# A change to a kernel

A Trainium2 kernel in raw Bass. Each change is traced through the code before it is run; then its result is given, and at the end why.

## The inputs

From the reference program:

~~~python
D_MODEL = 1024
BATCH = 1
SEQ = 1024
DEPTH = 2
DEC_BATCH = 8
DEC_SEQ = 16
PAST_LEN = 2048
CHUNK = 64
N_MIXERS = 2
N_CONV_LAYERS = (DEPTH + 1) // 2
N_HGRN_LAYERS = DEPTH // 2
CONV_K = 31
HG_HEADS = 8
HG_DK = D_MODEL // HG_HEADS
HG_DV = D_MODEL // HG_HEADS
HG_BLOCK = 16
D_FF = 2816
FFN_K = 3
EPS = 1e-6
kernel_name = 'hybrid_conformer_hgrn2_stream_step'
_drawn_inputs = setup_inputs
def setup_inputs(seed: int = 0) -> dict:
    key = jax.random.key(seed)
    ks = iter(jax.random.split(key, 32))
    def nrm(shape, scale):
        return jax.random.normal(next(ks), shape, jnp.float32) * scale
    D, F = D_MODEL, D_FF
    NC, NH = N_CONV_LAYERS, N_HGRN_LAYERS
    return {
        'x_prompt': nrm((BATCH, SEQ, D), 1.0),
        'x_sample': nrm((DEC_BATCH, DEC_SEQ, D), 1.0),
        'cache_conv': nrm((NC, DEC_BATCH, CONV_K - 1, D), 0.5),
        'state_hgrn': nrm((NH, DEC_BATCH, HG_HEADS, HG_DK, HG_DV), 0.5),
        'cache_ffn': nrm((DEPTH, DEC_BATCH, FFN_K - 1, 2 * F), 1.0),
        'norm_mix_w': 1.0 + nrm((DEPTH, D), 0.02),
        'norm_ffn_w': 1.0 + nrm((DEPTH, D), 0.02),
        'norm_final_w': 1.0 + nrm((D,), 0.02),
        'cv_w_pw1': nrm((NC, D, 2 * D), D ** -0.5),
        'cv_b_pw1': nrm((NC, 2 * D), 0.02),
        'cv_w_dw': nrm((NC, CONV_K, D), CONV_K ** -0.5),
        'cv_b_dw': nrm((NC, D), 0.02),
        'cv_ln_g': 1.0 + nrm((NC, D), 0.02),
        'cv_ln_b': nrm((NC, D), 0.02),
        'cv_w_pw2': nrm((NC, D, D), D ** -0.5),
        'cv_b_pw2': nrm((NC, D), 0.02),
        'hg_w_in': nrm((NH, D, 4 * D), D ** -0.5),
        'hg_lb_logits': nrm((NH, D), 0.5),
        'hg_norm_w': 1.0 + nrm((NH, D), 0.02),
        'hg_w_o': nrm((NH, D, D), D ** -0.5),
        'ff_w_up': nrm((DEPTH, D, 2 * F), D ** -0.5),
        'ff_b_up': nrm((DEPTH, 2 * F), 0.02),
        'ff_w_dw': nrm((DEPTH, FFN_K, 2 * F), FFN_K ** -0.5),
        'ff_b_dw': nrm((DEPTH, 2 * F), 0.02),
        'ff_w_down': nrm((DEPTH, F, D), F ** -0.5),
        'ff_b_down': nrm((DEPTH, D), 0.02),
    }
def setup_inputs(seed=0):
    import zlib
    import numpy as np
    out = dict(_drawn_inputs(seed))
    spreads = {}
    factors = {'norm_final_w': 8.2,
     'cv_ln_g': 2.974,
     'cv_ln_b': 3.327,
     'hg_norm_w': 22.359,
     'cv_b_pw2': 2.715,
     'ff_b_dw': 3.55,
     'ff_b_down': 2.781}
    for name, (base, spread) in spreads.items():
        noise = np.random.default_rng([zlib.crc32(name.encode()), seed]).standard_normal(out[name].shape)
        drawn = base * np.exp(spread * noise) if base else spread * noise
        out[name] = __import__('jax').numpy.asarray(drawn.astype(out[name].dtype))
    for name, factor in factors.items():
        out[name] = (out[name] * factor).astype(out[name].dtype)
    return out
~~~

## The kernel

This version passes the check below. Parts that the changes do not touch are left out, as marked.

~~~python
from contextlib import ExitStack
import concourse.bass as bass
from concourse import mybir
ALU = mybir.AluOpType
ACT = mybir.ActivationFunctionType
F32 = mybir.dt.float32
F32R = mybir.dt.float32r
U8 = mybir.dt.uint8
P = 128
D = 1024
SEQ = 1024
NB, NS = 8, 16
T = SEQ + NB * NS
# ... lines 14 to 17 left out
BLK = 32
# ... lines 19 to 30 left out
PCH = SEQ // P
# ... lines 32 to 77 left out
JOINED = (2, 4, 6)
A_CHUNKS = 5
WIDE = 6 * P // 4
# ... lines 81 to 94 left out
for _h in range(HEADS):
# ... lines 96 to 99 left out
    SMALLS += [(_n, _h) for _n in ("KT", "DS", "NS", "O")]
# ... lines 101 to 111 left out
NARROW = ("SUM", "J2B", "J4B", "J6B", "NS")
def small_place(what):
    return 1 if what in NARROW else 0
# ... lines 115 to 133 left out
def build(nc, d_w, d_x, d_par, d_taps, d_ffp, d_fhist, d_chist, d_state, d_const, d_mask,
          o_y, o_convp, o_convs, o_hgp, o_hgs, o_ffn):
    with ExitStack() as ctx:
# ... lines 137 to 173 left out
        GS = over("GS", XH_AT + GS_AT, [P, NB * NS])
        OPS = over("OPS", W_AT, [P, RING, 1024], F32R)
        RAW = [over("RAW0", XH_AT + RAW0_AT, [P, 2, 1024]), over("RAW1", X_AT + 4 * T, [P, 2, 1024])]
        U = over("U", XH_AT + U_AT, [P, 2, 2 + SEQ + NB * (2 + NS)])
        C = over("C", X_AT + KD * T - 2 * (SEQ + NB * (2 + NS)), [P, 2, SEQ + NB * (2 + NS)])
# ... lines 179 to 189 left out
        WH = sb("WH", [P, 2, 1024], F32R)
        WL = sb("WL", [P, 2, 1024], F32R)
        HGA = sb("HGA", [P, ARENA_F])
        at = [0]
        def cut(*shape, of=None):
# ... lines 195 to 204 left out
        GLUS = [cut(PW + NB * SW, of=HGA) for _ in range(3)]
        WT_FLAT = cut(4 * BLK * SW, of=HGA)
        WT = WT_FLAT.rearrange("p (g t i) -> p g t i", g=BLK, t=2)
        TAPS = cut(CONV_K, KD, of=HGA)
        squares_at = at[0]
        XT = [cut(BLK, COLS, of=HGA) for _ in range(2)]
        XT_LAST = [XT_END[:, t * BLK * COLS:(t + 1) * BLK * COLS].rearrange("p (g b) -> p g b", g=BLK) for t in range(2)]
        WT_LAST = WT_END[:].rearrange("p (g t i) -> p g t i", g=BLK, t=2)
        BT = cut(COLS, BLK, of=HGA)
        STMP = cut(NB, BLK, of=HGA)
        at[0] = squares_at
        CSQ = cut(3, T, of=HGA)
        CACC = WT_FLAT[:, 2 * BLK * SW:2 * BLK * SW + T]
        at[0] = 4 * T
        LSQ = cut(NCH * KD, CW, of=HGA)
# ... lines 220 to 223 left out
        EXT = 2 + SEQ + NB * (2 + NS)
# ... lines 225 to 240 left out
        QFS = [cut(T, of=HGA) for _ in range(2)]
        KRS = [cut(T, of=HGA) for _ in range(2)]
        FG = cut(T, of=HGA)
        TOT = cut(T, of=HGA)
        GATE = cut(T, of=HGA)
        VF_FLAT = cut(T, of=HGA)
        VF = VF_FLAT.rearrange("p (c t) -> p c t", c=TCH)
        VT = cut(TCH, P, of=HGA)
        KT = cut(TCH, P, of=HGA)
        SC = cut(TCH, P, of=HGA)
        OSQ = cut(TCH, P, of=HGA)
        SIN = cut(NB, P, of=HGA)
        ST = cut(PCH, P, of=HGA)
        VM = cut(NB, P, of=HGA)
        MASK = cut(LEVELS * P // 4, of=HGA).bitcast(U8).rearrange("p (l c) -> p l c", l=LEVELS)
# ... lines 256 to 354 left out
        def way_op(r):
# ... lines 356 to 358 left out
            else:
                of = WH if (slot - 2) % 4 < 2 else WL
                v = of[:, (slot - 2) // 4, slot % 2 * 512:(slot % 2 + 1) * 512]
# ... lines 362 to 387 left out
        BANKS = ctx.enter_context(nc.psum_tensor("BANKS", [P, 8, 512], F32))
# ... lines 389 to 408 left out
        def chunk(what, c):
            return small(what)[:, c * P:(c + 1) * P]
        def part_chunks(l, part):
            if part == "A":
                return 0, A_CHUNKS
            return A_CHUNKS, TCH if l < JOINED[1] else PCH
        def wide(h, part):
            if part == "A":
                return X[:, KD - 1, 0:A_CHUNKS * WIDE]
            home = X[:, KD - 2, :] if h < HEADS - 1 else QFS[h % 2 ^ 1]
            return home[:, 0:(TCH - A_CHUNKS) * WIDE]
        def joined_out(l, part, i, n=1):
            at = SMALL_AT[small_place(f"J{l}{part}")] + 2 * P * i
            return FLAT[:, at:at + 2 * P * n]
# ... lines 423 to 508 left out
        def third(k):
            return slice(k * CW, (k + 1) * CW)
# ... lines 511 to 540 left out
        def blocks(eng, c, quarters=range(4)):
            for q in quarters:
                own = slice(q * BLK, (q + 1) * BLK)
                for t in range(2):
                    taps = bass.AP(WPD.tensor, (c * P + q * BLK) * WPAD + (1 - t) * BLK,
                                   [[1, BLK], [WPAD, BLK], [1, BLK]])
                    if c < KD - 1:
                        eng.dma_start(WT[own, :, t, own], taps).then_inc(wt_in, 16)
                    else:
                        eng.dma_start(WT_LAST[own, :, t, own], taps).then_inc(last_in, 16)
        block = ctx.enter_context(nc.Block())
        @block.sync
        def _(sp):
# ... lines 554 to 561 left out
            def ffn(layer, u0):
# ... lines 563 to 573 left out
                def op_load(s):
                    out = OPS[:, RING_AT[s % RING], :].bitcast(F32)
                    loaded = next(of for of in op_in if s in of)
# ... lines 577 to 708 left out
            for m in range(KD):
                u, cols = U_WO + m, slice(m * P, (m + 1) * P)
# ... lines 711 to 716 left out
                if m == 2:
                    full_small(sp, "O", HEADS - 1)
# ... lines 719 to 937 left out
        def _(pe):
# ... lines 939 to 941 left out
            def product(n, parts, lows=None, hand_over=False, between=None):
                last = len(parts) - 1
                for k, (wh, wl, xh, xl) in enumerate(parts):
# ... lines 945 to 948 left out
                    for q, (w, x) in enumerate(((wh, xh), (wh, xl), (wl, xh))):
                        for c in range(NCH):
                            ins = nc.tensor.matmul(ps_bank(n, c), w, x[:, third(c)],
                                                   start=(k == 0 and q == 0), stop=(k == last and q == 2),
                                                   skip_group_check=between is not None)
# ... lines 954 to 972 left out
            def ffn(layer, t0, u0, m0, q0, last=None):
                def product_part(i, s, pairs):
                    r = PRODUCTS * (layer * UP_ROWS + i) + s
                    w, out = op(r), region(i, s)
                    for p in pairs:
# ... lines 978 to 980 left out
                        for q, (a, b) in enumerate(((0, 0), (0, 1), (1, 0))):
                            for c in range(2):
                                cols = slice(c * SUB, (c + 1) * SUB)
                                ins = nc.tensor.matmul(out[:, cols], w[:, a, p, :], x[:, b, cols],
                                                       start=s in OPENS and p == 0 and q == 0,
                                                       stop=p == PAIRS - 1 and q == 2, skip_group_check=True)
                    if p == PAIRS - 1:
                        ins.then_inc(up_done, 1)
                def ready(i, s):
# ... lines 990 to 992 left out
                    else:
                        loaded = next(of for of in op_in if s in of)
# ... lines 995 to 1044 left out
                def way_couple(q, n):
                    for s in range(PRODUCTS):
                        for ab in range(2):
# ... lines 1048 to 1063 left out
                            for p in range(2):
# ... lines 1065 to 1067 left out
                                for k, (a, b) in enumerate(((0, 0), (0, 1), (1, 0))):
                                    for c in range(2):
                                        cols = slice(c * SUB, (c + 1) * SUB)
                                        ins = nc.tensor.matmul(out[:, cols], w[:, a, p, :], x[:, b, cols],
                                                               start=s in OPENS and p == 0 and k == 0,
                                                               stop=p == 1 and k == 2, skip_group_check=True)
# ... lines 1074 to 1096 left out
            def convolved(c, g0=0, g1=BLK):
# ... lines 1098 to 1106 left out
                for g in range(g0, g1):
# ... lines 1108 to 1111 left out
                    for t in range(2):
                        blocks_of = xt[t][:, g, :].rearrange("p (r b) -> p r b", r=1).broadcast_to([P, times, COLS])
                        ins = nc.tensor.matmul(out, wt[:, g, t, :], blocks_of, start=t == 0, stop=t == 1,
                                               skip_group_check=True)
# ... lines 1116 to 1123 left out
            def mean(k, c):
# ... lines 1125 to 1129 left out
                ins = nc.tensor.matmul(ps_bank(T_MEAN, c), NEG_MEAN, (MSUM if k < EARLY else X[:, k, :])[:, third(c)],
                                       start=k < EARLY, stop=k == KD - 1, skip_group_check=True)
# ... lines 1132 to 1189 left out
            def variance(c):
                if c == 0:
                    free_slot(T_VAR)
                for p in range(KD // 2):
                    pe.wait_ge(pair_rdy, KD // 2 * c + p + 1)
                    for t in range(NCH):
                        ins = nc.tensor.matmul(ps_bank(T_VAR, c)[:, t * P:(t + 1) * P],
                                               LSQ[:, KD * c + 2 * p, t * P:(t + 1) * P], ONES,
                                               start=p == 0 and t == 0, stop=p == KD // 2 - 1 and t == NCH - 1,
                                               skip_group_check=True)
# ... lines 1200 to 1205 left out
                    ins = nc.tensor.matmul(MB[:, c % 2, t * P:(t + 1) * P], ONES,
                                           DIAG[:, c * CW + t * P:c * CW + (t + 1) * P], start=True, stop=True)
                ins.then_inc(spread_full, 1)
            variance(0)
            variance(1)
            spread_norm(0)
            variance(2)
            free_slot(T_PW2 + 1)
            idle_products(2, ps_bank(T_PW2 + 1, 2))
            spread_norm(1)
            idle_products(1, ps_bank(T_PW2 + 1, 2))
            spread_norm(2)
            idle_products(3, ps_bank(T_PW2 + 1, 2))
            pe.wait_ge(w_split, U_PW2 + 2)
            free_slot(T_PW2)
            def ln_row(j, c, k):
                s = (U_PW2 + j) % 2
                pe.wait_ge(ln_lo, KD * c + k + 1)
                wh, wl = WH[:, s, k * P:(k + 1) * P], WL[:, s, k * P:(k + 1) * P]
                for q, (w, x) in enumerate(((wh, XH), (wh, XL), (wl, XH))):
                    ins = nc.tensor.matmul(ps_bank(T_PW2 + j, c), w, x[:, k, third(c)],
                                           start=(k == 0 and q == 0), stop=(k == KD - 1 and q == 2),
                                           skip_group_check=True)
                return ins
            for c in range(NCH - 1):
                for k in range(KD):
                    for j in range(2):
                        ln_row(j, c, k)
            for j in range(2):
                for k in range(KD):
                    ins = ln_row(j, NCH - 1, k)
                ins.then_inc(ps_full, 1 if j else T_PW2 + 1 - pw1_tile("C", KD - 1))
            for m in range(2, KD):
                big(T_PW2 + m, U_PW2 + m, hand_over=m == KD - 1)
            ffn(0, T_F0, U_F0, M_F0, Q_F0)
            def part(what, h, k0, k1, lows=None):
                a = big_no(what, h)
                s = (U_HG + a) % 2
                if k0 == 0:
                    pe.wait_ge(w_split, U_HG + a + 1)
                    if (what, h) == ("F", 0):
                        emptied(pe, T_HG - 2)
                    elif (what, h) == ("Q", 0):
                        emptied(pe, T_HG - 1)
                for k in range(k0, k1):
                    if lows is not None:
                        pe.wait_ge(x_lo, lows + k + 1)
                    wh, wl = WH[:, s, k * P:(k + 1) * P], WL[:, s, k * P:(k + 1) * P]
                    for q, (w, x) in enumerate(((wh, XH), (wh, XL), (wl, XH))):
                        for c in range(NCH):
                            if k == 0 and q == 0 and a > 1:
                                if c < NCH - 1:
                                    pe.wait_ge(a_bank, (NCH - 1) * (a - 2) + c + 1)
                                else:
                                    pe.wait_ge(a_free, a)
                            ins = nc.tensor.matmul(big_place(what, h)[:, c, :], w, x[:, k, third(c)],
                                                   start=(k == 0 and q == 0), stop=(k == KD - 1 and q == 2),
                                                   skip_group_check=True)
                if k1 == KD:
                    ins.then_inc(a_full, 1)
            def first_values():
                a = big_no("V", 0)
                s = (U_HG + a) % 2
                pe.wait_ge(w_split, U_HG + a + 1)
                for c in range(NCH):
                    if c < NCH - 1:
                        pe.wait_ge(bank_read, c + 1)
                    else:
                        emptied_big(pe, "F", 0)
                    for k in range(KD):
                        wh, wl = WH[:, s, k * P:(k + 1) * P], WL[:, s, k * P:(k + 1) * P]
                        for q, (w, x) in enumerate(((wh, XH), (wh, XL), (wl, XH))):
                            ins = nc.tensor.matmul(big_place("V", 0)[:, c, :], w, x[:, k, third(c)],
                                                   start=(k == 0 and q == 0), stop=(k == KD - 1 and q == 2))
                ins.then_inc(a_full, 1)
            def take(what, h):
                n = small_rank(what, h)
                if n:
                    pe.wait_ge(s_free[small_place(what)], n)
                elif small_place(what):
# ... lines 1286 to 1291 stand in the diff
                elif h == 0:
                    emptied_big(pe, "V", h)
                pe.wait_ge(kq, h * (LEVELS + 1) + l + 1)
# ... lines 1295 to 1302 stand in the diff
                pe.wait_ge(kq, h * (LEVELS + 1) + 3 + n)
                pe.wait_ge(q_wide, 2 * len(JOINED) * h + n + 1)
                take(f"J{l}{part}", h)
# ... lines 1306 to 1317 stand in the diff
                take("VT", h)
                if h:
                    stream_sums()
                for c in range(TCH):
                    ins = nc.tensor.transpose(chunk("VT", c), VF[:, c, :], IDENT)
                ins.then_inc(s_full, 1)
            def stream_sums():
                nc.tensor.matmul(STREAM_SUMS, ONES, OSQ[:, PCH, :], start=True, stop=True)
            def keys(h):
                pe.wait_ge(kq, (h + 1) * (LEVELS + 1))
                take("KT", h)
                for c in range(TCH):
                    ins = nc.tensor.transpose(chunk("KT", c), KRS[h % 2][:, c * P:(c + 1) * P], IDENT)
                ins.then_inc(s_full, 1)
            def stream_states(h):
                emptied_small(pe, "KT", h)
                pe.wait_ge(vm_rdy, h + 1)
                take("NS", h)
                for b in range(0, NB, 4):
                    rows = slice(b * NS, (b + 4) * NS)
                    ins = nc.tensor.matmul(small("NS")[:, b * P:(b + 4) * P], KT[rows, PCH, :], VM[rows, b:b + 4, :],
                                           start=True, stop=True)
                ins.then_inc(s_full, 1)
            def state_steps(h):
                take("DS", h)
                for c in range(PCH):
                    ins = nc.tensor.matmul(chunk("DS", c), KT[:, c, :], VT[:, c, :], start=True, stop=True)
                ins.then_inc(s_full, 1)
            def outputs(h):
                emptied_small(pe, "DS", h)
                pe.wait_ge(state_in, 16 * (h + 1))
                take("O", h)
                q = QFS[h % 2]
                for c in range(TCH):
                    nc.tensor.matmul(chunk("O", c), VT[:, c, :], SC[:, c, :], start=True, stop=c in (0, PCH))
                    if 0 < c < PCH:
                        nc.tensor.matmul(chunk("O", c), ST[:, c - 1, :], q[:, c * P:(c + 1) * P],
# ... lines 1355 to 1362 stand in the diff
                take("SUM", h)
                if h == HEADS - 1:
                    emptied_small(pe, "O", h)
                    stream_sums()
                squares = OSQ.rearrange("p c t -> p (c t)")
                for a in range(0, SEQ, 512):
                    ins = nc.tensor.matmul(small("SUM")[:, a:a + 512], ONES, squares[:, a:a + 512], start=True, stop=True)
                ins.then_inc(s_full, 1)
            part("F", 0, 0, KD, lows=P_HG)
            part("Q", 0, 0, 5)
            stats(M_HG, Q_HG)
            part("Q", 0, 5, KD)
            first_values()
            scores(0, 0)
            part("G", 0, 0, 4)
            scores(1, 0)
            part("G", 0, 4, KD)
            for h in range(HEADS - 2):
                if h:
                    part("G", h, 0, 2)
                    sums(h - 1)
                    part("G", h, 2, 3)
                    scores(0, h)
                    part("G", h, 3, 5)
                    scores(1, h)
                    part("G", h, 5, KD)
                joined(2, "A", h)
                part("V", h + 1, 0, 1)
                joined(2, "B", h)
                part("V", h + 1, 1, 3)
                values(h)
                part("V", h + 1, 3, 6)
                joined(4, "A", h)
                part("V", h + 1, 6, KD)
                joined(4, "B", h)
                part("F", h + 1, 0, 6)
                joined(6, "A", h)
                part("F", h + 1, 6, KD)
                joined(6, "B", h)
                part("Q", h + 1, 0, 3)
                keys(h)
                part("Q", h + 1, 3, 5)
                state_steps(h)
                stream_states(h)
                part("Q", h + 1, 5, KD)
                outputs(h)
            h = HEADS - 2
            part("V", h + 1, 0, 2)
            sums(h - 1)
            part("V", h + 1, 2, 3)
            values(h)
            part("V", h + 1, 3, 4)
            scores(0, h)
            part("V", h + 1, 4, 6)
            scores(1, h)
            part("V", h + 1, 6, KD)
            joined(2, "A", h)
            part("F", h + 1, 0, 1)
            joined(2, "B", h)
            part("F", h + 1, 1, 4)
            joined(4, "A", h)
            part("F", h + 1, 4, 5)
            joined(4, "B", h)
            part("F", h + 1, 5, KD)
            joined(6, "A", h)
            part("Q", h + 1, 0, 1)
            joined(6, "B", h)
            part("Q", h + 1, 1, 4)
            keys(h)
            part("Q", h + 1, 4, 5)
            state_steps(h)
            stream_states(h)
            part("Q", h + 1, 5, KD)
            outputs(h)
            h = HEADS - 1
            part("G", h - 1, 0, 2)
            sums(h - 1)
            part("G", h - 1, 2, 3)
            scores(0, h)
            part("G", h - 1, 3, 5)
# ... lines 1443 to 1456 left out
            def first_out(k0, k1, highs=True, lows=True):
# ... lines 1458 to 1462 left out
                for k in range(k0, k1):
                    wh, wl = WH[:, s, k * P:(k + 1) * P], WL[:, s, k * P:(k + 1) * P]
                    if highs:
                        pe.wait_ge(x_hi, P_WO + k + 1)
                        for q, w in enumerate((wh, wl)):
                            for c in range(NCH):
                                nc.tensor.matmul(ps_bank(T_HG, c), w, XH[:, k, third(c)], start=(k == 0 and q == 0),
                                                 stop=False, skip_group_check=True)
                    if lows:
                        pe.wait_ge(x_lo, P_WO + k + 1)
                        for c in range(NCH):
                            ins = nc.tensor.matmul(ps_bank(T_HG, c), wh, XL[:, k, third(c)], start=False,
                                                   stop=k == KD - 1, skip_group_check=True)
# ... lines 1476 to 1488 left out
            def projected(m, k0, k1):
                u = U_WO + m
                s = u % 2
                if k0 == 0:
                    pe.wait_ge(w_split, u + 1)
                    if m == 1:
                        emptied_small(pe, "SUM", HEADS - 1)
                        emptied_small(pe, "O", HEADS - 1)
                    else:
                        free_slot(T_HG + m)
                for k in range(k0, k1):
# ... lines 1500 to 1502 left out
                    for q, (w, x) in enumerate(((wh, XH), (wh, XL), (wl, XH))):
                        for c in range(NCH):
                            ins = nc.tensor.matmul(ps_bank(T_HG + m, c), w, x[:, k, third(c)],
                                                   start=(k == 0 and q == 0), stop=(k == KD - 1 and q == 2),
                                                   skip_group_check=True)
# ... lines 1508 to 1511 left out
            def last_out():
                k, s = KD - 1, U_WO % 2
                wh, wl = WH[:, s, k * P:(k + 1) * P], WL[:, s, k * P:(k + 1) * P]
                for c in range(NCH):
                    pe.wait_ge(x_hi, P_WO + KD + c)
                    for w in (wh, wl):
                        nc.tensor.matmul(ps_bank(T_HG, c), w, XH[:, k, third(c)], start=False, stop=False,
                                         skip_group_check=True)
                    pe.wait_ge(x_lo, P_WO + KD + c)
                    ins = nc.tensor.matmul(ps_bank(T_HG, c), wh, XL[:, k, third(c)], start=False, stop=True,
                                           skip_group_check=True)
# ... lines 1523 to 1536 left out
            def fin_sum(c):
# ... lines 1538 to 1540 left out
                for squares in (ACC, SQ[:, 1, :]):
                    if squares is not ACC:
                        pe.wait_ge(last_sq, c + 1)
                    for t in range(NCH):
                        a = c * CW + t * P
                        ins = nc.tensor.matmul(MB[:, c % 2, t * P:(t + 1) * P], squares[:, a:a + P], ONES,
                                               start=squares is ACC and t == 0,
                                               stop=squares is not ACC and t == NCH - 1, skip_group_check=True)
# ... lines 1549 to 1571 left out
        def _(act):
# ... lines 1573 to 1611 left out
            def history_out(c):
                act.wait_ge(glu_done, c + 1)
                act.dma_start(o_convs[c], streams(c)[:, :, NS:NS + HIST]).then_inc(cache_out[c % 3], 16)
# ... lines 1615 to 1638 left out
            def new_streams(c):
                act.wait_ge(stmp_rdy, TOEPLITZ.index(c) + 1)
                A(X[:, c, SEQ:T].rearrange("p (b s) -> p b s", b=NB), STMP[:, :, 0:NS], ACT.Copy).then_inc(str_rdy, 1)
# ... lines 1642 to 1713 left out
            def ffn(layer, t0, m0, q0, gain, late):
# ... lines 1715 to 1823 left out
                def tap(i, half):
# ... lines 1825 to 1837 left out
                    ac.inc(A(UOUT[:, at, 2:].rearrange("p (b s) -> p b s", b=NB),
                             U[:, half, 2 + SEQ:].rearrange("p (b s) -> p b s", b=NB)[:, :, NS:NS + 2],
# ... lines 1840 to 1968 left out
            def load_state(h):
                act.dma_start(SIN, d_state[h]).then_inc(state_in, 16)
# ... lines 1971 to 1981 left out
            def stream_root():
                return A(OSQ[:, PCH, :], STREAM_SUMS, ACT.Sqrt, bias=EPSC, scale=1.0 / P)
# ... lines 1984 to 1992 left out
            def states_out(h):
                emptied_small(act, "DS", h)
                act.dma_start(o_hgp[h], ST[:, PCH - 1, :]).then_inc(state_out, 16)
                emptied_small(act, "NS", h)
                act.dma_start(o_hgs[h], VM).then_inc(state_out, 16)
            def output_of(h):
                full_small(act, "O", h)
                act.wait_ge(norm_rdy, h)
                A(flat(OSQ), small("O"), ACT.Square).then_inc(osq_rdy, 1)
                if h == 0:
                    act.wait_ge(kept, 16 * KD)
                A(X[:, h, :], small("O"), ACT.Copy).then_inc(s_free[small_place("O")], 1)
# ... lines 2005 to 2007 left out
            def widened(l, h):
                n = len(JOINED) * h + JOINED.index(l)
# ... lines 2010 to 2012 left out
                elif h == HEADS - 1:
                    emptied_small(act, "O", h - 1)
                m = 1 << (l - 1)
                for part in "AB":
                    c0, c1 = part_chunks(l, part)
                    q = QFS[h % 2][:, c0 * P:c1 * P].rearrange("p (g w) -> p g w", w=4 * m)[:, :, m:]
                    w = wide(h, part)[:, 0:(c1 - c0) * WIDE].rearrange("p (g w) -> p g w", w=6 * m)[:, :, 0:3 * m]
# ... lines 2020 to 2094 left out
        def _(dve):
# ... lines 2096 to 2101 left out
            for b in range(3):
                V.memset(GLUS[b][:, 0:HIST], 0.0)
                V.memset(GLUS[b][:, SEQ + HIST:PW], 0.0)
                dc.inc(V.memset(GLUS[b][:, PW:].rearrange("p (b s) -> p b s", b=NB)[:, :, HIST + NS:SW], 0.0))
# ... lines 2106 to 2153 left out
            def glu_of(c):
                xc, x_str, glu, g_str = glu_parts(c)
                g_new, s_new, n = glu[:, HIST:HIST + SEQ], g_str[:, :, HIST:HIST + NS], pw1_tile("V", c)
# ... lines 2157 to 2169 left out
            def taps(c, k0, k1):
# ... lines 2171 to 2174 left out
                for k in range(k0, k1):
                    w = TAPS[:, k, c:c + 1]
                    last = k == CONV_K - 1
                    for dst, sums, src in ((xc[:, 0:SEQ] if last else SUMS, SUMS, glu[:, k:k + SEQ]),
                                           (x_str, x_str, g_str[:, :, k:k + NS])):
# ... lines 2180 to 2586 left out
            def key(h):
                mine()
                V.tensor_scalar(KRS[h % 2], FG, -1.0, 1.0, ALU.mult, ALU.add).then_inc(kq, 1)
# ... lines 2590 to 2596 left out
            def pick(l, h):
                what = f"L{l}"
                n = TCH if l < STREAM_LEVELS else PCH
# ... lines 2600 to 2606 left out
            def own(h):
                full_small(dve, "L0", h)
                emptied_big(dve, "Q", h)
                V.tensor_tensor(QFS[h % 2], QFS[h % 2], FG, ALU.mult).then_inc(kq, 1)
                pick(0, h)
            def raised(l, h):
                w, m = (T if l < STREAM_LEVELS else SEQ), 1 << (l - 1)
                kr = KRS[h % 2][:, 0:w].rearrange("p (b h m) -> p b h m", h=2, m=m)
                qf = QFS[h % 2][:, 0:w].rearrange("p (b h m) -> p b h m", h=2, m=m)
# ... lines 2616 to 2622 left out
            def widened(l, h):
                m = 1 << (l - 1)
                a, w = tot[l - 1]
                dve.wait_ge(q_rdy, len(JOINED) * h + JOINED.index(l) + 1)
                if l == JOINED[0]:
                    if h == 0:
                        dve.wait_ge(kept, 16 * KD)
                    elif h == HEADS - 1:
                        emptied_small(dve, "O", h - 1)
                def of(part):
                    c0, c1 = part_chunks(l, part)
                    q = QFS[h % 2][:, c0 * P:c1 * P].rearrange("p (g f m) -> p g f m", f=4, m=m)
                    x = wide(h, part)[:, 0:(c1 - c0) * WIDE].rearrange("p (g f m) -> p g f m", f=6, m=m)
                    g = P // (4 * m)
                    d = TOT[:, a + 4 * g * c0:a + 4 * g * c1].rearrange("p (g f) -> p g f", f=4)
                    return q, x, d, g * (c1 - c0)
                for part in "AB":
                    q, x, d, n = of(part)
# ... lines 2641 to 2643 left out
                for i, part in enumerate("AB"):
                    q, x, d, n = of(part)
# ... lines 2646 to 2653 left out
            def joined_raised(l, h):
                full_small(dve, f"J{l}B", h)
                dc.inc(raised(l, h))
                if l < JOINED[-1]:
# ... lines 2658 to 2661 left out
            def picks(l, part, h):
                full_small(dve, f"J{l}{part}", h)
                m = 1 << (l - 1)
                c0, c1 = part_chunks(l, part)
                n = c1 - c0
                data = joined_out(l, part, 0, n).rearrange("p (c w) -> p c w", w=2 * P)[:, :, 0:WIDE].rearrange(
                    "p c (g f m) -> p c g f m", f=6, m=m)
                to = SC[:, c0:c1, :].rearrange("p c (g f m) -> p c g f m", f=4, m=m)
# ... lines 2670 to 2682 left out
                if (l, part) == (JOINED[1], "B"):
                    dc.inc(V.copy_predicated(SC[:, PCH, :], MASK[:, l, :], joined_out(l, part, n)[:, 0:P]))
# ... lines 2685 to 2695 left out
            def gated(h):
                emptied_small(dve, "O", h)
# ... lines 2698 to 2705 left out
            def stream_values(h):
# ... lines 2707 to 2709 left out
                V.tensor_tensor(VM, VT[:, PCH:PCH + 1, :].broadcast_to([P, NB, P]),
                                ROWM.rearrange("p (b a) -> p b a", a=1).broadcast_to([P, NB, P]), ALU.mult
                                ).then_inc(vm_rdy, 1)
            def states(h):
                full_small(dve, "DS", h)
                a, w = tot[LEVELS - 1]
                for c in range(PCH):
                    if c == 0:
                        ins = V.tensor_copy(ST[:, 0, :], chunk("DS", 0))
                    else:
                        mine()
                        ins = V.scalar_tensor_tensor(out=ST[:, c, :], in0=ST[:, c - 1, :],
                                                     scalar=TOT[:, a + c:a + c + 1], in1=chunk("DS", c),
                                                     op0=ALU.mult, op1=ALU.add)
                    if c < PCH - 1:
                        dc.inc(ins)
                ins.then_inc(s_free[small_place("DS")], 1)
            def stream_states(h):
                full_small(dve, "NS", h)
# ... lines 2729 to 2731 left out
                dc.inc(V.tensor_tensor(VM, SIN, decay.broadcast_to([P, NB, P]), ALU.mult))
                mine()
                vm = VM.rearrange("p b v -> p (b v)")
                V.tensor_tensor(vm, vm, small("NS"), ALU.add).then_inc(s_free[small_place("NS")], 1)
# ... lines 2736 to 2749 left out
            projected("Q", 0, QFS[0])
# ... lines 2751 to 2755 left out
            for h in range(HEADS):
# ... lines 2757 to 2762 left out
                own(h)
# ... lines 2764 to 2800 left out
                projected("Q", h + 1, QFS[(h + 1) % 2])
# ... lines 2802 to 2876 left out
def kernel(x_prompt, x_sample, cache_conv, state_hgrn, cache_ffn,
# ... lines 2878 to 2911 left out
    of = [dict(zip("QFVG", (w_in[k * HEADS + h] for k in range(4))),
               W=w_o[:, :, h, :].transpose(1, 0, 2).reshape(P, 1024)) for h in range(HEADS)]
    stream += [of[0]["F"], of[0]["Q"]]
    for h in range(HEADS):
        stream += [of[h]["V"], of[h]["G"]] + ([of[h - 1]["W"]] if h else [])
        stream += [of[h + 1]["F"], of[h + 1]["Q"]] if h + 1 < HEADS else []
    stream.append(of[HEADS - 1]["W"])
    stream += ffn_units(1)
    assert len(stream) == UNITS
    x = np.concatenate([arr(x_prompt)[0], arr(x_sample).reshape(NB * NS, D)])
# ... lines 2922 to 2934 left out
    const = np.concatenate([(s == t), np.ones((P, P), bool), (s // NS == np.arange(NB)[None, :])], 1)
# ... lines 2936 to 2942 left out
    ins = {"w": np.stack(stream), "x": x, "par": par, "taps": taps, "ffp": ffp, "fhist": fhist, "chist": chist,
           "state": state, "const": const.astype(np.float32), "mask": mask.astype(np.float32)}
# ... lines 2945 to 2961 left out
    return (y[:SEQ][None], y[SEQ:].reshape(NB, NS, D), convp, hgp, f[:, None, 0:2], convs, hgs,
            f[:, 2:].reshape(2, NB, 2, 2 * FF))
~~~

## The check

Each version is built for the chip and then run in the instruction-level simulator with its race detector on. The run must end, and the outputs must be finite and agree with the reference within bounds. A version can fail by a data race, a semaphore race, a deadlock, NaN or inf, wrong values, a read of memory that it has not written, or a refusal by the build. The simulator fills memory that was never written with NaN and refuses most reads of bytes that still belong to an earlier tile.

## Change 1, to the kernel above

~~~diff
--- before.py
+++ after.py
@@ -1286,6 +1286,12 @@
                     pe.wait_ge(mb_free, M_HG + 3)
                 else:
                     emptied_big(pe, "Q", 0)
+            HALVES = (slice(0, P // 2), slice(P // 2, P))
+            def near_scores(out, h, c, halves=HALVES):
+                k, q = KRS[h % 2][:, c * P:(c + 1) * P], QFS[h % 2][:, c * P:(c + 1) * P]
+                for own in halves:
+                    ins = nc.tensor.matmul(out[own, own], k[:, own], q[:, own], start=True, stop=True)
+                return ins
             def scores(l, h):
                 if l == 0:
                     emptied_big(pe, "Q", h)
@@ -1295,8 +1301,7 @@
                 what = f"L{l}"
                 take(what, h)
                 for c in range(TCH):
-                    a = slice(c * P, (c + 1) * P)
-                    ins = nc.tensor.matmul(chunk(what, c), KRS[h % 2][:, a], QFS[h % 2][:, a], start=True, stop=True)
+                    ins = near_scores(chunk(what, c), h, c, HALVES if l or h else (slice(0, P),))
                 ins.then_inc(s_full, 1)
             def joined(l, part, h):
                 n = 2 * JOINED.index(l) + (part == "B")
@@ -1306,12 +1311,14 @@
                 c0, c1 = part_chunks(l, part)
                 for c in range(c0, c1):
                     q = wide(h, part)[:, (c - c0) * WIDE:(c - c0 + 1) * WIDE]
-                    ins = nc.tensor.matmul(joined_out(l, part, c - c0)[:, 0:WIDE], KRS[h % 2][:, c * P:(c + 1) * P], q,
-                                           start=True, stop=True)
+                    out, k = joined_out(l, part, c - c0)[:, 0:WIDE], KRS[h % 2][:, c * P:(c + 1) * P]
+                    if l == JOINED[-1] or (h == 0 and l == JOINED[0]):
+                        ins = nc.tensor.matmul(out, k, q, start=True, stop=True)
+                    else:
+                        for own, of in zip(HALVES, (slice(0, WIDE // 2), slice(WIDE // 2, WIDE))):
+                            ins = nc.tensor.matmul(out[own, of], k[:, own], q[:, of], start=True, stop=True)
                 if (l, part) == (JOINED[1], "B"):
-                    a = slice(PCH * P, T)
-                    ins = nc.tensor.matmul(joined_out(l, part, PCH - c0)[:, 0:P], KRS[h % 2][:, a], QFS[h % 2][:, a],
-                                           start=True, stop=True)
+                    ins = near_scores(joined_out(l, part, PCH - c0)[:, 0:P], h, PCH)
                 ins.then_inc(s_full, 1)
             def values(h):
                 emptied_big(pe, "V", h)
@@ -1355,8 +1362,9 @@
                                          start=False, stop=True)
                 for b in range(NB):
                     a = PCH * P + b * NS
-                    ins = nc.tensor.matmul(chunk("O", PCH)[:, b * NS:(b + 1) * NS], SIN[:, b, :],
-                                           q[:, a:a + NS], start=False, stop=True, skip_group_check=True)
+                    for own in HALVES:
+                        ins = nc.tensor.matmul(chunk("O", PCH)[own, b * NS:(b + 1) * NS], SIN[:, b, own],
+                                               q[:, a:a + NS], start=False, stop=True, skip_group_check=True)
                 ins.then_inc(s_full, 1)
             def sums(h):
                 pe.wait_ge(osq_rdy, h + 1)
~~~

### Trace

1. The diff, hunk by hunk.
- Hunk 1 adds `HALVES` (0:64, 64:128) and `near_scores`, which writes `out[own, own]` from `k[:, own]` and `q[:, own]` with `start=True, stop=True`.
- Hunk 2: `scores` calls `near_scores` on `chunk(what, c)`; the full 128 × 128 product stays only for `l == 0, h == 0`. It touches PSUM places `L0`, `L1` and `s_full`.
- Hunk 3: `joined` keeps the full product for `l == 6` and for `h == 0, l == 2`. Otherwise it writes `out[own, of]` with 96 columns per half. The stream chunk of `J4B` goes through `near_scores`.
- Hunk 4: in `outputs`, each stream matmul into `chunk("O", PCH)` becomes two, one per partition half, with `start=False`.

2. Shapes. `T = 1152`, so `TCH = 9`, `PCH = 8`, `WIDE = 192`. In `near_scores` the stationary operand is 128 × 64, the moving operand 128 × 64, and the output 64 × 64 starting at PSUM partition 0 or 64. The Trainium skill, "TensorE: Matmul & The Clock Gate", states that the output's start partition is the column tile and must be 0, 32, 64 or 96; both starts qualify. Both operands start at SBUF partition 0 and span 128 partitions, so every new matmul is in one row tile. Writes to one bank from two column tiles are the permitted kind.

3. Semaphores. Each function still ends in one `ins.then_inc(s_full, 1)` on the last matmul issued. No wait is removed. Matmuls complete in program order on TensorE, so the last one covers the added ones. Counts on `s_full`, `kq`, `q_wide` and `s_free` are unchanged, which closes deadlock and semaphore race.

4. Are the needed scores inside the diagonal blocks? With `m = 1 << (l - 1)`, level 1 pairs tokens within blocks of 2 and level 0 within 1, both inside a 64-token half. For `joined`, a group spans `4 * m` tokens and `6 * m` wide columns. For `l = 2`: 8 tokens, 12 columns, 16 groups; groups 0 to 7 fill columns 0:96 and belong to tokens 0:64. For `l = 4`: 32 tokens, 48 columns, 4 groups; groups 0 and 1 fill 0:96. So `zip(HALVES, ...)` pairs keys with their own queries. For `l = 6` the group is 128 tokens and the full product is kept. Stream chunk tokens pair within 16-token streams. The printed pick is `V.copy_predicated(SC[:, PCH, :], MASK[:, l, :], ...)`, a selection, so stale finite values outside the blocks are not multiplied in. The bodies of `pick` and `picks` are left out.

5. Are the skipped blocks ever unwritten when VectorE reads them? The picks read all 128 partitions. Place 0 is first filled by `scores(0, 0)` in full: 9 chunks, columns 0:1152. Later readers of place 0: `L1` reads 0:1152; `J4A` reads up to `256 * 4 + 192 = 1216`, but `joined(2, "A", 0)` ran earlier in full over the same 192-column windows. Place 1 (`NARROW`): `joined(2, "B", 0)` has `part_chunks` 5 to 9, four windows at 0, 256, 512, 768, each 192 wide, in full. `J4B` uses windows 0 to 2 and the stream chunk at `joined_out(l, part, 3)[:, 0:P]`, columns 768:896, inside the fourth window. In the order for `h = 0`, `joined(2, "B", h)` precedes `joined(4, "B", h)`. Every byte read was written by an earlier full matmul, so neither NaN fill nor an unwritten read arises.

6. Written-bits in `scores` and `joined`. Every matmul there has `start=True, stop=True` and nothing accumulates. The Trainium skill, "PSUM — Partial Sum Buffer", states that a start matmul clears bits, not data, over the bank in the quadrants it writes. A half clears two quadrants only, and leaves data of other chunks readable.

7. Accumulation in `outputs`. At `c = 8`: `matmul(chunk("O", c), VT[:, c, :], SC[:, c, :], start=True, stop=c in (0, PCH))` writes 128 partitions × 128 columns and sets the bits on all four quadrants. It is the last start matmul of the loop, so nothing clears them afterwards. For `b = 0`: partitions 0:64, columns 0:16 get `SIN[:, 0, 0:64].T @ q[:, 1024:1040]` added; then partitions 64:128 get `SIN[:, 0, 64:128]`. For `b = 3`: columns 48:64, `q[:, 1072:1088]`. For `b = 7`: columns 112:128, `q[:, 1136:1152]`. Each element is added exactly once, and the free columns of `SIN[:, b, :]` are the output partitions, so the split equals the old product. `skip_group_check=True` stays on these lines.

8. Do partial clears earlier disturb later accumulating groups? `O` chunks 1 to 7 each open with a full-partition `start=True` immediately before their `start=False` partner. `variance`, `part` and `projected` also open with a full start. The changed matmuls write subsets of the regions the old ones wrote, so they clear no bank that the old ones left alone. `STREAM_SUMS` is written with `start=True` and is untouched by the diff.

9. Hazards with other engines. Each new matmul reads a slice of `KRS`, `QFS`, `wide(...)` or `SIN` that the replaced matmul read under the waits `kq`, `q_wide` and `state_in`, and writes under `take(...)`. A new question: VectorE now reads bytes whose last writer is an older matmul. That writer precedes the current `s_full` increment on the same engine, so `full_small` orders it. If a skipped block had last been read by ScalarE or VectorE, read after read needs no data order, and the bank exclusion still comes from `take`'s `pe.wait_ge(s_free[small_place(what)], n)`.

10. Stale contents. Skipped blocks hold results of earlier matmuls, all finite outputs that the kernel consumes. A predicated copy leaves `SC` untouched where the mask is off. If the left-out picks multiplied by the mask, finite times zero would still give zero.

11. Weighing. No fault follows from the printed lines. The build-side uncertainty is the 64-column matmul with output at partition 64, which step 2 finds legal. The riskiest new access is VectorE's read of the skipped blocks of `joined_out(4, "B", 3)[:, 0:P]` at `h = 0`; it is closed by `if l == JOINED[-1] or (h == 0 and l == JOINED[0]):`, which fills columns 768:960 of place 1 in full beforehand. The forecast is that the version builds, runs to the end and matches the reference.

Verdict before the run: it passes the check (chance of passing: 80 in 100).

### Result

The version passed the check. It also gave the right result on a Trainium2 chip.

## Why change 1 passed

A near version read memory that it had not written, or went out of bounds:

~~~text
RuntimeError: Attempt to read data for psum tensor BANKS (id: 1) accessed memory that's partially uninitialized
~~~

From that version to this one:

~~~diff
--- before.py
+++ after.py
@@ -1288,7 +1288,7 @@
                     emptied_big(pe, "Q", 0)
             HALVES = (slice(0, P // 2), slice(P // 2, P))
-            def near_scores(out, h, c):
+            def near_scores(out, h, c, halves=HALVES):
                 k, q = KRS[h % 2][:, c * P:(c + 1) * P], QFS[h % 2][:, c * P:(c + 1) * P]
-                for own in HALVES:
+                for own in halves:
                     ins = nc.tensor.matmul(out[own, own], k[:, own], q[:, own], start=True, stop=True)
                 return ins
@@ -1302,5 +1302,5 @@
                 take(what, h)
                 for c in range(TCH):
-                    ins = near_scores(chunk(what, c), h, c)
+                    ins = near_scores(chunk(what, c), h, c, HALVES if l or h else (slice(0, P),))
                 ins.then_inc(s_full, 1)
             def joined(l, part, h):
@@ -1313,5 +1313,5 @@
                     q = wide(h, part)[:, (c - c0) * WIDE:(c - c0 + 1) * WIDE]
                     out, k = joined_out(l, part, c - c0)[:, 0:WIDE], KRS[h % 2][:, c * P:(c + 1) * P]
-                    if l == JOINED[-1]:
+                    if l == JOINED[-1] or (h == 0 and l == JOINED[0]):
                         ins = nc.tensor.matmul(out, k, q, start=True, stop=True)
                     else:
~~~

The change makes most score matmuls (those of `l == 6` stay whole) write only the diagonal blocks, `out[own, own]` and `out[own, of]`, while the picks read all 128 partitions of `joined_out(l, part, n)[:, 0:P]` and of the 192-column windows. The skipped blocks must therefore already hold written data. That rule comes from the message: the simulator refuses a read of `BANKS` that is "partially uninitialized", whatever the mask later selects.

Two conditions keep the first use of each place whole. `HALVES if l or h else (slice(0, P),)` makes `scores(0, 0)` write 9 × 128 = 1152 columns on all partitions. `h == 0 and l == JOINED[0]` makes `joined(2, "A", 0)` write five full windows, up to column 4 × 256 + 192 = 1216, and `joined(2, "B", 0)` four, up to 960. The stream chunk of `J4B`, columns 768:896, lies inside the fourth.

The near version lacked both conditions, so its first picks met blocks that the halved matmuls had skipped. The message names neither instruction nor columns. The likely reader is a VectorE pick at `h = 0`; which place failed first is not shown, and each condition alone was not run. The chip run shows separately that the stale blocks did not reach this version's result.

The trace in hindsight. Step 5 decided it, naming both first-use conditions that the near version lacked; its columns 1152, 1216 and 768:896 recount correctly, as does the 960 of step 11. Steps 4, 5 and 10 rested partly on left-out lines: the rest of the bodies of `pick` and `picks`, and the place layout behind `small` and `SMALL_AT`; the group layout of `wide` can be read from the printed `rearrange` calls of `widened`. Step 8's claim that no new bank is cleared holds because each new output is a slice of the old one. The result settles the doubt in step 11, which step 2 had answered from the skill page: the 64-column matmul with output at partition 64 builds and gave right values on the chip.

To carry over. When matmuls are narrowed to part of a PSUM region that a later instruction still reads whole, even under a mask, check for each place that an earlier full write covers every skipped partition and column before the first such read.
